# A change to a kernel

A Trainium2 kernel in Tile. Each change is traced through the code before it is run; then its result is given, and at the end why.

## The inputs

From the reference program:

~~~python
D_MODEL = 1024
BATCH = 1
SEQ = 1024
DEPTH = 2
CTX_LEN = 256
GRID_W = 64
N_MIXERS = 2
N_ATTN_LAYERS = (DEPTH + 1) // 2
N_SSD_LAYERS = DEPTH // 2
EPS = 1e-6
ATTN_HEAD_DIM = 64
ATTN_HEADS = D_MODEL // ATTN_HEAD_DIM
ATTN_KV_HEADS = 4
ATTN_GROUP = ATTN_HEADS // ATTN_KV_HEADS
ATTN_WIDTH = ATTN_HEADS * ATTN_HEAD_DIM
ATTN_KV_WIDTH = ATTN_KV_HEADS * ATTN_HEAD_DIM
ATTN_IN = 2 * ATTN_WIDTH + 2 * ATTN_KV_WIDTH
WINDOW = 128
BLOCK = 128
ROPE_BASE = 10000.0
SSD_WIDTH = 2 * D_MODEL
SSD_HEAD_DIM = 64
SSD_HEADS = SSD_WIDTH // SSD_HEAD_DIM
SSD_GROUPS = 8
SSD_HEADS_PER_GROUP = SSD_HEADS // SSD_GROUPS
SSD_STATE = 128
SSD_CONV = 5
SSD_CHUNK = 128
SSD_CONV_DIM = SSD_WIDTH + 2 * SSD_GROUPS * SSD_STATE
SSD_IN = SSD_WIDTH + SSD_CONV_DIM + 2 * SSD_HEADS
kernel_name = "hybrid_swa_ssd_diffusion_prefix"
_drawn_inputs = setup_inputs
def setup_inputs(seed: int = 0) -> dict:
    key = jax.random.key(seed)
    ks = jax.random.split(key, 20)
    f32 = jnp.float32
    nrm = lambda k, shape, s: jax.random.normal(k, shape, f32) * s
    dt0 = jnp.exp(jax.random.uniform(ks[12], (N_SSD_LAYERS, 2, SSD_HEADS), f32,
                                     math.log(1e-3), math.log(1e-1)))
    return {
        'x': nrm(ks[0], (BATCH, SEQ, D_MODEL), 1.0),
        'c': nrm(ks[1], (BATCH, D_MODEL), 1.0),
        'ctx': nrm(ks[2], (BATCH, CTX_LEN, D_MODEL), 1.0),
        'c_ctx': nrm(ks[3], (D_MODEL,), 1.0),
        'w_ada': nrm(ks[4], (DEPTH, D_MODEL, 3 * D_MODEL), 0.5 * D_MODEL ** -0.5),
        'b_ada': nrm(ks[5], (DEPTH, 3 * D_MODEL), 0.02),
        'attn_w_in': nrm(ks[6], (N_ATTN_LAYERS, D_MODEL, ATTN_IN), D_MODEL ** -0.5),
        'attn_sink': nrm(ks[7], (N_ATTN_LAYERS, ATTN_HEADS), 0.5),
        'attn_w_out': nrm(ks[8], (N_ATTN_LAYERS, ATTN_WIDTH, D_MODEL), ATTN_WIDTH ** -0.5),
        'ssd_w_in': nrm(ks[9], (N_SSD_LAYERS, D_MODEL, SSD_IN), D_MODEL ** -0.5),
        'ssd_conv_w': nrm(ks[10], (N_SSD_LAYERS, SSD_CONV, SSD_CONV_DIM), SSD_CONV ** -0.5),
        'ssd_conv_b': nrm(ks[11], (N_SSD_LAYERS, SSD_CONV_DIM), 0.02),
        'ssd_dt_bias': dt0 + jnp.log(-jnp.expm1(-dt0)),
        'ssd_a_log': jnp.log(jax.random.uniform(ks[13], (N_SSD_LAYERS, 2, SSD_HEADS), f32, 1.0, 16.0)),
        'ssd_d': 1.0 + nrm(ks[14], (N_SSD_LAYERS, SSD_HEADS), 0.1),
        'ssd_norm_w': 1.0 + nrm(ks[15], (N_SSD_LAYERS, SSD_WIDTH), 0.1),
        'ssd_w_out': nrm(ks[16], (N_SSD_LAYERS, SSD_WIDTH, D_MODEL), SSD_WIDTH ** -0.5),
        'final_norm_w': 1.0 + nrm(ks[17], (D_MODEL,), 0.1),
    }
def setup_inputs(seed=0):
    import zlib
    import numpy as np
    out = dict(_drawn_inputs(seed))
    spreads = {}
    factors = {'ctx': 3.868, 'attn_sink': 8.0, 'ssd_conv_b': 6.717, 'ssd_d': 4.949}
    for name, (base, spread) in spreads.items():
        noise = np.random.default_rng([zlib.crc32(name.encode()), seed]).standard_normal(out[name].shape)
        drawn = base * np.exp(spread * noise) if base else spread * noise
        out[name] = __import__('jax').numpy.asarray(drawn.astype(out[name].dtype))
    for name, factor in factors.items():
        out[name] = (out[name] * factor).astype(out[name].dtype)
    return out
~~~

## The kernel

This version passes the check below. Parts that the changes do not touch are left out, as marked.

~~~python
from contextlib import ExitStack
import concourse.bass as bass
import concourse.tile as tile
from concourse import mybir
from concourse._compat import with_exitstack
from concourse.masks import make_identity
F32 = mybir.dt.float32
BF16 = mybir.dt.bfloat16
F32R = mybir.dt.float32r
AF = mybir.ActivationFunctionType
ALU = mybir.AluOpType
PSUM = bass.MemoryType.PSUM
DRAM = bass.MemoryType.DRAM
P = 128
D = 1024
KT = D // P
LAT = 1024
CTX = 256
EPS = 1e-6
NEG = -1.0e30
BIG = 1.0e30
TT = [(0, 512), (512, 512), (1024, 256)]
HEADS = 16
KV = 4
HD = 64
SCALE = HD ** -0.5
G = 8
R = 4
HP = 64
NST = 128
NCH = LAT // P
NCC = CTX // P
SW = 2048
BUFS = dict(
    wr=2, wh=2, wl=2, arow=1, sqt=2, ut=3, ar=2, ah=2, al=2,
    pj=1, S=2, pt=2, pv=1,
    rope_b=2, qf=3, qh=3, ql=2, kHH=2, kLL=2, qs=2, sgt=2, sm=7, mx=2, nm=2, es=2, sums=2, ph=2, pl=2, co=1, ot=2,
    oraw=3, h1=2, wada=2, sqa=1,
    craw=3, cacc512=4, cacc256=1, bT512=2, bT256=1, cT512=3, cth2=2, xn3=3, xn2=1, bn3=3, bn2=1, sz=8, xw=2, hf=2, hb=8, bc=2, M=2, y2=1, y=2, xs=1, uT=2,
    ss=2, sk=2, dg=2, st=2, po=1, pcb=1,
)
NORM_POOL = 2
AHEAD = 1
PLP = ()
PACE = 2
_STOP = None
class Kernel:
    def __init__(self, ctx, tc, a, dump=None):
        self.ctx, self.tc, self.nc, self.a = ctx, tc, tc.nc, a
        self.dump = dump or {}
        self.n = 0
    def pool(self, name, bufs=1, space=None, ctx=None, side=None):
        kw = {} if side is None else {"side": side}
        if space is not None:
            kw["space"] = space
        if space != DRAM:
            kw["reuse_waits"] = "tile"
        return (ctx or self.ctx).enter_context(self.tc.tile_pool(name=name, bufs=bufs, **kw))
    def t(self, pool, shape, dt, tag, bufs=None):
        self.n += 1
        kw = {"bufs": bufs or BUFS.get(tag, 1)}
        return pool.tile(shape, dt, tag=tag, name=f"{tag}_{self.n}", **kw)
    def build(self):
# ... lines 64 to 76 left out
        self.h_d = [[t(self.dr, [P, n], F32, f"h{k}_{i}") for i, (_, n) in enumerate(TT)] for k in range(KT)]
        with ExitStack() as c1:
            self.load_cond(self.pool("cond", ctx=c1))
        self.layer0()
        if _STOP == "attn":
            return
        with ExitStack() as c1:
            self.psA = self.pool("psB", space=PSUM, ctx=c1)
            self.layer1(c1)
    def load_cond(self, p):
        nc, t, cp = self.nc, self.t, self.cp
        cc = t(p, [P, KT, 2], F32, "cc")
        nc.sync.dma_start(cc, self.a["cc"].rearrange("p (k c) -> p k c", k=KT))
        th = t(p, [P, KT, 2], F32, "cth")
        nc.scalar.activation(th, cc, AF.Tanh, scale=0.5)
        nc.vector.tensor_scalar_mul(cc, cc, 0.5)
        cs = t(p, [P, KT, 2], F32, "cs")
        nc.vector.scalar_tensor_tensor(cs, in0=th, scalar=1.0, in1=cc, op0=ALU.add, op1=ALU.mult)
        self.cs = t(cp, [P, KT, 4], F32R, "csr")
        nc.vector.tensor_copy(self.cs[:, :, 0:2], cs)
        nc.vector.tensor_sub(self.cs[:, :, 2:4], cs, self.cs[:, :, 0:2])
        self.bada = t(cp, [P, 2, 24], F32, "bada")
        nc.sync.dma_start(self.bada, self.a["bada"].rearrange("p (l t) -> p l t", l=2))
    def adaln_col(self, layer, n, pool, ps, g=1, raw=None):
        nc, t = self.nc, self.t
        st = {}
        def step(q):
            if q == 0:
                st["ps"] = t(ps, [P, 1024], F32, "S")[:, :512]
            if raw is None:
                w = t(pool, [P, g, 512], F32, "ar")
                nc.sync.dma_start(w, self.a["w_ada"][layer, n, q * g : (q + 1) * g].rearrange("k p c -> p k c"))
            else:
                w = raw[:, q * g : (q + 1) * g]
            h = t(pool, [P, g, 512], F32R, "ah")
            l = t(pool, [P, g, 512], F32R, "al")
            nc.scalar.copy(h, w)
            nc.vector.tensor_sub(l, w, h)
            for x in range(g):
                k = q * g + x
                nc.tensor.matmul(st["ps"][:4], self.cs[:, k, :], h[:, x], start=k == 0, stop=False)
                nc.tensor.matmul(st["ps"][:4], self.cs[:, k, :], l[:, x], start=False, stop=k == KT - 1)
        def fin():
            row = t(pool, [P, 512], F32, "arow")[:4]
            nc.scalar.copy(row, st["ps"][:4])
            mt = t(ps, [P, 512], F32, "pt")
            for j in range(4):
                nc.tensor.transpose(mt[:, 4 * j : 4 * j + 4], row[:, j * P : (j + 1) * P], self.ident[:4, :4])
            m = self.mod[layer][:, n * 4 : n * 4 + 4, :]
            mv = mt[:, :16].rearrange("p (a b) -> p a b", b=4)
            nc.vector.tensor_tensor(m, mv[:, :, 0:2], self.bada[:, layer, n * 4 : n * 4 + 4].unsqueeze(2).broadcast_to([P, 4, 2]), op=ALU.add)
            nc.vector.tensor_tensor(m, mv[:, :, 2:4], m, op=ALU.add)
            if n // 2 == 1:
                nc.vector.tensor_scalar_add(m, m, 1.0)
            if n // 2 == 2 and layer == 0:
                nc.vector.tensor_scalar_mul(m, m, 0.5)
        return [lambda q=q: step(q) for q in range(KT // g)] + [fin]
    def split_w(self, raw, shape, eng=None):
        nc = self.nc
        h = self.t(self.wp, shape, F32R, "wh")
        nc.scalar.copy(h, raw)
        l = self.t(self.wp, shape, F32R, "wl")
        (eng or nc.vector).tensor_tensor(l, raw, h, op=ALU.subtract)
        return h, l
    def load_w(self, src, kt=KT, cols=P, eng=None):
        raw = self.t(self.wp, [P, kt, cols], F32, "wr")
        self.nc.sync.dma_start(raw, src.rearrange("p (k c) -> p k c", k=kt))
        return self.split_w(raw, [P, kt, cols], eng)
    def mm3(self, ps, pairs):
        n = len(pairs)
        for i, (lh, ll, rh, rl) in enumerate(pairs):
            self.nc.tensor.matmul(ps, lh, rh, start=i == 0, stop=False)
            self.nc.tensor.matmul(ps, lh, rl, start=False, stop=False)
            self.nc.tensor.matmul(ps, ll, rh, start=False, stop=i == n - 1)
    def proj(self, pspool, w, i, tag="pj", m=P):
        return self.proj_h(pspool, [w], self.uH, self.uL, i, tag, m)
    def load_halves(self, src, eng=None):
        return [self.load_w(src[:, e * 512 : (e + 1) * 512], 4, eng=eng) for e in range(2)]
    def proj_h(self, pspool, ws, rH, rL, i, tag="pj", m=P):
        n = TT[i][1]
        e = KT // len(ws)
        ps = self.t(pspool, [P, 1024 if tag == "S" else 512], F32, tag)
        self.mm3(ps[:m, :n], [(ws[k // e][0][:, k % e, :m], ws[k // e][1][:, k % e, :m], rH[i][:, k, :], rL[i][:, k, :]) for k in range(KT)])
        return ps
    def rstd(self, pool, pspool, sq, n, width):
        nc = self.nc
        ps = self.t(pspool, [P, 512], F32, "pj")
# ... lines 164 to 179 left out
    def alloc_u(self):
        self.uH = [self.t(self.up, [P, KT, n], F32R, f"uH{i}") for i, (_, n) in enumerate(TT)]
        self.uL = [self.t(self.up, [P, KT, n], F32R, f"uL{i}") for i, (_, n) in enumerate(TT)]
    def modulate(self, layer, pool, h, i, n, k):
        nc = self.nc
        c = 0 if i < 2 else 1
        m = self.mod[layer]
        sc, sh = m[:, 8 + k, c : c + 1], m[:, k, c : c + 1]
        uh = self.uH[i][:, k, :]
        nc.scalar.activation(uh, h, AF.Identity, scale=sc, bias=sh)
        nc.vector.tensor_scalar(out=h, in0=h, scalar1=sc, scalar2=sh, op0=ALU.mult, op1=ALU.add)
        eng = nc.gpsimd if k % 4 == 3 else nc.vector
        eng.tensor_tensor(self.uL[i][:, k, :], h, uh, op=ALU.subtract)
    def xin(self, i):
        s, n = TT[i]
        return self.a["xT"][:, s : s + n] if i < 2 else self.a["ctxT"]
    def layer0(self):
        nc, t, a = self.nc, self.t, self.a
        cps = ExitStack()
        BUFS.update(S=1, pj=4)
        self.psA = self.pool("psA", space=PSUM, ctx=cps)
        NB = (LAT + CTX) // P
        self.alloc_u()
        cw = ExitStack()
        self.wp = self.pool("wq", ctx=cw)
        with ExitStack() as c1:
            self.norm0(c1)
        ckv = ExitStack()
        kvp = self.pool("kv", ctx=ckv, side="right")
        self.v = t(kvp, [P, NB, KV, 2 * HD], F32R, "v")
        self.kHH = [t(kvp, [P, LAT + CTX], F32R, f"kHH{j}") for j in range(KV)]
        self.kL = [t(kvp, [P, LAT + CTX], F32R, f"kL{x}") for x in range(KV // 2)]
        self.sel = t(kvp, [R, 2, P], F32, "sel")
        nc.sync.dma_start(self.sel, a["sel"])
        self.mask = t(kvp, [P, 1152], BF16, "mask")
        self.nsink = t(kvp, [P, HEADS], F32, "nsink")
        self.sink = t(kvp, [P, HEADS], F32, "sink")
        with ExitStack() as c1:
            p = self.pool("qp", ctx=c1)
            self.qkvg(p)
        if "u" in self.dump:
            for i, (s, n) in enumerate(TT):
                self.dump_split("u", self.uH[i], self.uL[i], i, n, s)
        cw.close()
        cps.close()
        with ExitStack() as c1:
            BUFS.update(S=2, pj=1)
            self.psA = self.pool("psT", space=PSUM, ctx=c1)
            self.attention(c1)
            BUFS.update(pj=2)
        ckv.close()
    def norm0(self, c0):
        nc, t = self.nc, self.t
        ps = self.psA
        p1 = self.pool("n0", ctx=c0, side="right")
        hs, raws = {}, {}
        def load_x(i):
            n = TT[i][1]
            hs[i] = t(p1, [P, KT, n], F32, f"hin{i}")
            src = self.xin(i).rearrange("(k p) n -> p k n", p=P)
            for e in range(2):
                nc.sync.dma_start(hs[i][:, 4 * e : 4 * e + 4], src[:, 4 * e : 4 * e + 4])
        def load_ada(n):
            raws[n] = t(p1, [P, KT, 512], F32, "wada")
            for e in range(2):
                nc.sync.dma_start(raws[n][:, 4 * e : 4 * e + 4], self.a["w_ada"][0, n, 4 * e : 4 * e + 4].rearrange("k p c -> p k c"))
        def stats(i):
            n = TT[i][1]
            pn = t(ps, [P, 512], F32, "pj")
            for k in range(KT):
                sq = t(p1, [P, n], F32, "sqt")
                nc.scalar.activation(sq, hs[i][:, k], AF.Square)
                nc.tensor.matmul(pn[:, :n], self.ones, sq, start=k == 0, stop=k == KT - 1)
            r = t(p1, [P, n], F32, "sqa")
            nc.scalar.activation(r, pn[:, :n], AF.Sqrt, bias=self.eps, scale=1.0 / D)
            nc.vector.reciprocal(r, r)
            for k in range(KT):
                nc.vector.tensor_mul(hs[i][:, k], hs[i][:, k], r)
        load_x(0)
        for n in (0, 2, 1, 3):
            load_ada(n)
        load_x(1)
        load_x(2)
        stats(0)
        for n in (0, 2, 1, 3):
            for f in self.adaln_col(0, n, p1, ps, 2, raws[n]):
                f()
        for i in range(3):
            if i:
                stats(i)
            for k in range(KT):
                self.modulate(0, p1, hs[i][:, k], i, TT[i][1], k)
    def rope(self, pool, ps, i, out):
        nc = self.nc
        s, n = TT[i]
        b = self.t(pool, [P, 512], F32, "rope_b")
        s -= self.rope_o
        nc.vector.tensor_mul(out, ps, self.cos[:, s : s + n])
        nc.vector.stream_shuffle(b, ps, mask=[(j + 16) % 32 for j in range(32)])
        nc.gpsimd.tensor_tensor(b, b, self.sin[:, s : s + n], op=ALU.mult)
        nc.vector.tensor_add(out, out, b)
    def load_rope(self, p, s, n):
        self.rope_o = s
        self.cos = self.t(p, [P, n], F32, "cos")
        self.sin = self.t(p, [P, n], F32, "sin")
        self.nc.sync.dma_start(self.cos, self.a["cos"][:, s : s + n])
        self.nc.sync.dma_start(self.sin, self.a["sin"][:, s : s + n])
# ... lines 287 to 300 left out
    def q_step(self, p, w, x, i):
        nc = self.nc
        h, l = self.qk(p, self.proj_h(self.psA, w, self.uH, self.uL, i), i)
        z = (x // 2) % 2
        for e in range(2):
            nc.sync.dma_start(self.q_d[x // 2][i][2 * (x % 2) + e, z], h[e * HD : (e + 1) * HD, :].bitcast(F32))
            nc.sync.dma_start(self.q_d[x // 2][i][2 * (x % 2) + e, 1 - z], l[e * HD : (e + 1) * HD, :].bitcast(F32))
# ... lines 308 to 310 left out
        pj = self.proj_h(self.psA, w, self.uH, self.uL, i)
# ... lines 312 to 315 left out
    def qkvg(self, p):
        nc, t, a = self.nc, self.t, self.a
        ps = self.psA
# ... lines 319 to 323 left out
        NB = (LAT + CTX) // P
# ... lines 325 to 328 left out
        for layer, n in [(0, 4), (0, 5)] + [(1, n) for n in range(6)]:
            ada += self.adaln_col(layer, n, p, ps)
        def fill(m):
            for f in ada[:m]:
                f()
            del ada[:m]
# ... lines 335 to 365 left out
    def att_front(self, p, x, i, j, b):
        nc, t = self.nc, self.t
        ps = self.psA
# ... lines 369 to 380 left out
        W = len(kb) * P
# ... lines 382 to 384 left out
        for r in range(R):
            S = t(ps, [P, 1024], F32, "S")
# ... lines 387 to 405 left out
        ps = self.psA
# ... lines 407 to 433 left out
        oh = oH[i][:, 2 * j : 2 * j + 2, o : o + P]
        nc.scalar.copy(oh, ot)
        nc.gpsimd.tensor_tensor(oL[i][:, 2 * j : 2 * j + 2, o : o + P], ot, oh, op=ALU.subtract)
    def attention(self, c0):
        nc, t, a = self.nc, self.t, self.a
        ps = self.psA
        p = self.pool("att", ctx=c0)
        BUFS.update(wr=2, wh=3, wl=3)
# ... lines 442 to 447 left out
        def q1(x):
            self.q_step(pq, self.load_halves(a["wq"][x], nc.gpsimd), x, 1)
        def g1(x):
            self.g_step(pq, self.load_halves(a["wg"][x], nc.gpsimd), x, 1)
        def out_steps(i):
            s, n = TT[i]
            c = 0 if i < 2 else 1
            st = {}
            def one(m):
                p = self.po
                w = self.load_halves(a["wo"][m], nc.gpsimd)
                h1 = t(p, [P, n], F32, "h1")
                nc.sync.dma_start(h1, self.xin(i)[m * P : (m + 1) * P, :])
                pj = self.proj_h(ps, w, oH, oL, i, "S" if i == 1 and m % 3 else "pj")
                nc.vector.scalar_tensor_tensor(h1, in0=pj[:, :n], scalar=self.mod[0][:, 16 + m, c : c + 1], in1=h1, op0=ALU.mult, op1=ALU.add)
                nc.sync.dma_start(self.h_d[m][i], h1)
                if m == 0:
                    st["acc"] = t(p, [P, n], F32, "sqa")
                    nc.scalar.activation(st["acc"], h1, AF.Square)
                else:
                    sq = t(p, [P, n], F32, "ut")
                    nc.scalar.activation(sq, h1, AF.Square)
                    nc.gpsimd.tensor_tensor(st["acc"], st["acc"], sq, op=ALU.add)
            def fin():
                p = self.po
                r = self.rstd(p, ps, st["acc"], n, D)
                self.uH[i] = t(self.up, [P, KT, n], F32R, f"uH{i}")
                self.uL[i] = t(self.up, [P, KT, n], F32R, f"uL{i}")
                for k in range(KT):
                    h = t(p, [P, n], F32, "h1")
                    nc.sync.dma_start(h, self.h_d[k][i])
                    nc.vector.tensor_mul(h, h, r)
                    self.modulate(1, p, h, i, n, k)
            return [lambda m=m: one(m) for m in range(KT)] + [fin]
        pr = [lambda x=x: q1(x) for x in range(8)] + [lambda x=x: g1(x) for x in range(8)]
        fill = {2: pr[:5], 0: pr[5:], 1: out_steps(2) + out_steps(0)}
# ... lines 484 to 503 left out
                with self.tc.high_priority(offset=-300), self.tc.issue_after(self.last[max(-len(self.last), -PACE)]):
                    fl[done[i]]()
                done[i] += 1
        for f in out_steps(1):
            f()
        BUFS.update(wr=2, wh=2, wl=2)
        if "u1" in self.dump:
            for i, (s, n) in enumerate(TT):
                self.dump_split("u1", self.uH[i], self.uL[i], i, n, s)
    def layer1(self, c0):
        with ExitStack() as c1:
            self.ssd(c1)
        with ExitStack() as c1:
            self.wp = self.pool("wso", ctx=c1)
            self.ssd_out1(self.pool("out1", ctx=c1))
    def ssd_consts(self, p, c0):
        nc, t, a = self.nc, self.t, self.a
        ps = self.psA
        T = LAT + CTX
        NT = NCH + NCC
        dr = self.dr
        self.cw = t(p, [P, 32, 5], F32, "cw")
# ... lines 526 to 541 left out
        self.eal = t(p, [P, 64, NT], F32, "eal")
        self.acs_d = t(dr, [64, LAT], F32, "acs")
        eal_d = t(dr, [1, 64, NT], F32, "eald")
        with ExitStack() as c1:
            q = self.pool("dtp", ctx=c1)
            wr = t(q, [P, KT, 64], F32, "wdt")
            nc.sync.dma_start(wr, a["w_dt"].rearrange("p (k c) -> p k c", k=KT))
            wh = t(q, [P, KT, 64], F32R, "wdth")
            nc.scalar.copy(wh, wr)
            wl = t(q, [P, KT, 64], F32R, "wdtl")
            nc.vector.tensor_sub(wl, wr, wh)
            db = t(q, [64, 1], F32, "db")
            nc.sync.dma_start(db, a["dt_bias"])
            al = t(q, [64, 1], F32, "al")
            nc.sync.dma_start(al, a["a_log"])
            nc.scalar.activation(al, al, AF.Exp)
            nc.vector.tensor_scalar_mul(al, al, -1.0)
            dt = t(q, [64, T], F32, "dt")
            for i, (s, n) in enumerate(TT):
                pj = self.proj(ps, (wh, wl), i, m=64)
                nc.scalar.activation(dt[:, s : s + n], pj[:64, :n], AF.Identity, bias=db)
            w1 = t(q, [64, T], F32, "w1")
            w2 = t(q, [64, T], F32, "w2")
            w3 = t(q, [64, T], F32, "w3")
            nc.vector.scalar_tensor_tensor(w1, in0=dt, scalar=-1.0, in1=dt, op0=ALU.mult, op1=ALU.min)
            nc.scalar.activation(w1, w1, AF.Exp)
            nc.vector.tensor_scalar_add(w2, w1, 1.0)
# ... lines 569 to 572 left out
            nc.vector.tensor_mul(w1, w1, w3)
            nc.vector.tensor_add(w1, w1, w2)
            nc.vector.scalar_tensor_tensor(dt, in0=dt, scalar=0.0, in1=w1, op0=ALU.max, op1=ALU.add)
            ln = t(q, [64, T], F32, "ln")
            nc.vector.tensor_scalar_max(ln, dt, 1.0e-38)
            nc.scalar.activation(ln, ln, AF.Ln)
            da = w1
            nc.vector.tensor_scalar(out=da, in0=dt, scalar1=al, scalar2=None, op0=ALU.mult)
            keep = w2
            nc.vector.memset(keep, 1.0)
            kv = keep.rearrange("p (c n) -> p c n", n=P)
            nc.vector.memset(kv[:32, :, 0:1], 0.0)
            nc.vector.memset(kv[32:, :, P - 1 : P], 0.0)
            acs = w3
            nc.vector.tensor_tensor_scan(out=acs[:32], data0=keep[:32], data1=da[:32], initial=0.0, op0=ALU.mult, op1=ALU.add)
            nc.vector.tensor_tensor_scan(out=acs[32:, ::-1], data0=keep[32:, ::-1], data1=da[32:, ::-1], initial=0.0, op0=ALU.mult, op1=ALU.add)
            nc.sync.dma_start(self.acs_d, acs[:, :LAT])
            av = acs.rearrange("p (c n) -> p c n", n=P)
            tot = t(q, [64, NT], F32, "tot")
            nc.vector.tensor_copy(tot[:32], av[:32, :, P - 1])
            nc.vector.tensor_copy(tot[32:], av[32:, :, 0])
            et = t(q, [64, NT], F32, "et")
            nc.scalar.activation(et, tot, AF.Exp)
            nc.sync.dma_start(eal_d[0], et)
            nc.sync.dma_start(self.eal, eal_d.broadcast_to([P, 64, NT]))
            nc.vector.tensor_sub(ln, ln, acs)
            dd = w1
            nc.vector.tensor_sub(dd.rearrange("p (c n) -> p c n", n=P), tot.unsqueeze(2).broadcast_to([64, NT, P]), av)
            nc.scalar.activation(dd, dd, AF.Exp)
            nc.vector.tensor_mul(dd, dd, dt)
            nc.scalar.activation(acs, acs, AF.Exp)
            for c in range(NT):
                sl = slice(c * P, (c + 1) * P)
                pt = t(ps, [P, 512], F32, "pt")
                nc.tensor.transpose(pt[:, 0:64], dd[:, sl], self.ident[:64, :64])
                nc.scalar.copy(self.dtdec[:, c, :], pt[:, 0:64])
# ... lines 609 to 613 left out
                    nc.scalar.copy(self.vf[:, c, :], pt[:, 128:160])
                    nc.vector.tensor_sub(self.dl[:, c, :], pt[:, 160:192], self.vf[:, c, :])
                    nc.scalar.copy(self.dtb[:, c, :], pt[:, 224:256])
    def conv(self, p, ps, x, tts, pout, tag, use=None):
        nc, t = self.nc, self.t
        w = self.load_w(self.a["w_x"][x])
        raws, outs = {}, {}
        def taps(i):
            n = TT[i][1]
            raw = raws[i]
            acc = t(pout, [P, n], F32, f"{tag}{n}")
            nc.scalar.activation(acc, raw[:, 2 : 2 + n], AF.Identity, scale=self.cw[:, x, 2:3], bias=self.cb[:, x : x + 1])
            for j in (0, 1, 3, 4):
                nc.vector.scalar_tensor_tensor(acc, in0=raw[:, j : j + n], scalar=self.cw[:, x, j : j + 1], in1=acc, op0=ALU.mult, op1=ALU.add)
            th = t(p, [P, 512], F32, "cth2")[:, :n]
            nc.scalar.activation(th, acc, AF.Tanh)
            nc.vector.scalar_tensor_tensor(acc, in0=th, scalar=1.0, in1=acc, op0=ALU.add, op1=ALU.mult)
            outs[i] = acc
            if use is not None:
                use(i, acc)
        for i in tts:
            n = TT[i][1]
            raw = raws[i] = t(p, [P, 516], F32, "craw")
            pj = self.proj(ps, w, i)
            nc.scalar.copy(raw[:, 2 : 2 + n], pj[:, :n])
            if i != 1:
                nc.gpsimd.memset(raw[:, 0:2], 0.0)
            else:
                nc.gpsimd.tensor_copy(raw[:, 0:2], raws[0][:, 512:514])
                nc.gpsimd.tensor_copy(raws[0][:, 514:516], raw[:, 2:4])
            if i != 0:
                nc.gpsimd.memset(raw[:, 2 + n : 4 + n], 0.0)
                if i == 1:
                    taps(0)
                taps(i)
        return outs
    def ssd(self, c0):
        nc, t, a = self.nc, self.t, self.a
        ps = self.psA
        self.uN_d = [t(self.dr, [2, P, P * NCH], F32, f"uN{g}") for g in range(G)]
        self.wp = self.pool("ws", ctx=c0)
        self.ssd_consts(self.pool("ssdc", ctx=c0), c0)
        cf = ExitStack()
        pf = self.pool("front", ctx=cf, side="right")
        p = self.pool("scan", ctx=c0)
        GR = [(0, 4), (4, 4), (8, 2)]
        def toknat(dst, o):
            def use(i, acc):
                m = GR[i][1]
                pt = t(ps, [P, 512], F32, "pt")
                for x in range(m):
                    nc.tensor.transpose(pt[:, x * P : (x + 1) * P], acc[:, x * P : (x + 1) * P], self.ident)
                nc.scalar.copy(dst[i][:, :, o : o + P], pt[:, : m * P].rearrange("p (c n) -> p c n", n=P))
            return use
        def front(g):
            tts = (2, 0, 1) if g == 0 else (0, 1, 2)
            xn = [t(p, [P, m, R * HP], F32, f"xn{min(m, 3)}") for _, m in GR]
# ... lines 671 to 687 left out
        def scan(g, xn, bn, bT, cT, szs):
            X = lambda c: xn[c // 4][:, c % 4, :]
            B = lambda c: bn[c // 4][:, c % 4, :]
            def hd(d):
                return slice(32 * d + 4 * g, 32 * d + 4 * g + 4)
            def state(c, d):
                xw = t(p, [P, R, HP], F32, "xw")
                nc.gpsimd.tensor_tensor(xw, X(c).rearrange("p (r h) -> p r h", r=R),
                                        self.dtdec[:, c, hd(d)].unsqueeze(2).broadcast_to([P, R, HP]), op=ALU.mult)
                st = t(ps, [P, 256], F32, "st")
                nc.tensor.matmul(st, B(c), xw.rearrange("p r h -> p (r h)"), start=True, stop=True)
                return st
            def step(h, c, d, tag):
                st = state(c, d)
                hn = t(p, [P, R, HP], F32, tag)
                nc.gpsimd.tensor_tensor(hn, h, self.eal[:, hd(d), c].unsqueeze(2).broadcast_to([P, R, HP]), op=ALU.mult)
                nc.vector.tensor_add(hn, hn, st.rearrange("p (r h) -> p r h", r=R))
                return hn
            hs = []
            for d in range(2):
                first, second = (8, 9) if d == 0 else (9, 8)
                st = state(first, d)
                h = t(p, [P, R, HP], F32, "hf")
                nc.scalar.copy(h, st.rearrange("p (r h) -> p r h", r=R))
                hs.append(step(h, second, d, "hf" if d == 0 else "hb"))
            hb = {NCH - 1: hs[1]}
# ... lines 714 to 716 left out
            for c in range(NCH):
                cs = slice(c * P, (c + 1) * P)
                ch = slice(c % 4 * P, (c % 4 + 1) * P)
                bc = t(p, [P, 2, R, P], F32, "bc")
                for d in range(2):
                    nc.sync.dma_start(bc[:, d], self.acs_d[hd(d), cs].unsqueeze(0).broadcast_to([P, R, P]))
                nc.gpsimd.affine_select(out=bc[:, 0], in_=bc[:, 0], pattern=[[0, R], [1, P]], compare_op=ALU.is_ge, fill=BIG, base=0, channel_multiplier=-1)
                nc.gpsimd.affine_select(out=bc[:, 1], in_=bc[:, 1], pattern=[[0, R], [-1, P]], compare_op=ALU.is_gt, fill=BIG, base=0, channel_multiplier=1)
                M = t(p, [P, R, P], F32, "M")
                for r in range(R):
                    hr = 4 * g + r
                    nc.vector.scalar_tensor_tensor(M[:, r], in0=bc[:, 1, r], scalar=self.dl[:, c, hr : hr + 1], in1=bc[:, 0, r], op0=ALU.add, op1=ALU.min)
                    nc.scalar.activation(M[:, r], M[:, r], AF.Exp, bias=self.vf[:, c, hr : hr + 1])
                pcb = t(ps, [P, P], F32, "pcb")
                nc.tensor.matmul(pcb, bT[c // 4][:, ch], cT[c // 4][:, ch], start=True, stop=True)
                nc.vector.tensor_tensor(M, M, pcb.unsqueeze(1).broadcast_to([P, R, P]), op=ALU.mult)
                xs = t(p, [P, R, HP], F32, "xs")
                dg = t(p, [P, 1], F32, "dg")
                nc.vector.tensor_tensor_reduce(out=xs.rearrange("p r h -> p (r h)")[:, :P], in0=pcb, in1=self.ident, scale=1.0, scalar=0.0, op0=ALU.mult, op1=ALU.add, accum_out=dg)
                sk = t(p, [P, R], F32, "sk")
                nc.vector.scalar_tensor_tensor(sk, in0=self.dtb[:, c, 4 * g : 4 * g + 4], scalar=dg, in1=self.dsk[:, 4 * g : 4 * g + 4], op0=ALU.mult, op1=ALU.add)
                po = t(ps, [P, 512], F32, "po")
                nc.tensor.matmul(po[:, :256], cT[c // 4][:, ch], hf.rearrange("p r h -> p (r h)"), start=True, stop=True)
# ... lines 740 to 742 left out
                    nc.tensor.matmul(yd[:, r * HP : (r + 1) * HP], M[:, r], X(c)[:, r * HP : (r + 1) * HP], start=True, stop=True)
                if c < NCH - 1:
                    hf = step(hf, c, 0, "hf")
                y2 = t(p, [P, 2, R, HP], F32, "y2")
                nc.vector.tensor_tensor(y2, po.rearrange("p (d r h) -> p d r h", d=2, r=R),
                                        self.eacs[:, c, :].rearrange("p (d q) -> p d q", d=2)[:, :, 4 * g : 4 * g + 4].unsqueeze(3).broadcast_to([P, 2, R, HP]), op=ALU.mult)
                y = t(p, [P, R, HP], F32, "y")
                nc.gpsimd.tensor_tensor(xs, X(c).rearrange("p (r h) -> p r h", r=R), sk.unsqueeze(2).broadcast_to([P, R, HP]), op=ALU.mult)
                nc.gpsimd.tensor_tensor(y, y2[:, 0], y2[:, 1], op=ALU.add)
                nc.gpsimd.tensor_tensor(y, y, xs, op=ALU.add)
                nc.vector.tensor_add(y, y, yd.rearrange("p (r h) -> p r h", r=R))
                yf = y.rearrange("p r h -> p (r h)")
                nc.vector.tensor_mul(yf, yf, szs[c])
                ss = t(p, [P, 1], F32, "ss")
                nc.scalar.activation(y2[:, 0].rearrange("p r h -> p (r h)"), yf, AF.Square, scale=1.0 / 16.0, accum_out=ss)
                nc.gpsimd.tensor_scalar(out=ss, in0=ss, scalar1=4.0 * EPS, scalar2=None, op0=ALU.add)
                nc.gpsimd.tensor_tensor(ss, ss, self.half, op=ALU.pow)
                nc.vector.tensor_scalar_mul(yf, yf, ss)
                pt = t(ps, [P, 512], F32, "pt")
                uT = t(p, [P, 2, P], F32, "uT")
                for e in range(2):
                    nc.tensor.transpose(pt[:, e * P : (e + 1) * P], yf[:, e * P : (e + 1) * P], self.ident)
                    nc.scalar.activation(uT[:, e], pt[:, e * P : (e + 1) * P], AF.Copy, scale=self.nw[:, 2 * g + e : 2 * g + e + 1])
# ... lines 766 to 772 left out
        self.ssd_out0(po)
    def out_tail(self, p, i, h2, fw, st):
        nc, t, a = self.nc, self.t, self.a
        pn = t(self.psA, [P, 512], F32, "pj")
        nc.tensor.matmul(pn, self.ones, st, start=True, stop=True)
        r = t(p, [P, 512], F32, "sqa")
        nc.scalar.activation(r, pn, AF.Sqrt, bias=self.eps, scale=1.0 / D)
# ... lines 780 to 791 left out
    def out_split(self, p, uH, uL, k, i):
        nc = self.nc
        o = self.t(p, [P, 512], F32, "oraw")
        nc.sync.dma_start(o, self.uN_d[k // 2][k % 2, :, 512 * i : 512 * i + 512])
        nc.scalar.copy(uH[k // 8][:, k % 8, :], o)
        nc.vector.tensor_sub(uL[k // 8][:, k % 8, :], o, uH[k // 8][:, k % 8, :])
    def ssd_out0(self, p):
        nc, t, a = self.nc, self.t, self.a
        ps = self.psA
# ... lines 801 to 803 left out
        uL = [t(self.up, [P, KT, 512], F32R, f"uL{e}") for e in range(2)]
# ... lines 805 to 827 left out
    def ssd_out1(self, p):
        nc, t, a = self.nc, self.t, self.a
        ps = self.psA
        uH = [t(p, [P, KT, 512], F32R, f"oH{e}") for e in range(2)]
        uL = [t(p, [P, KT, 512], F32R, f"oL{e}") for e in range(2)]
        for k in range(16):
            self.out_split(p, uH, uL, k, 1)
        acc = t(p, [P, 512], F32, "sqa")
        h2 = []
        for m in range(KT):
            w = [self.load_w(a["w_so"][m, e]) for e in range(2)]
            h = t(p, [P, 512], F32, "h2", bufs=KT)
            nc.sync.dma_start(h, self.h_d[m][1])
            pj = t(ps, [P, 512], F32, "pj")
            self.mm3(pj, [(w[k // 8][0][:, k % 8, :], w[k // 8][1][:, k % 8, :], uH[k // 8][:, k % 8, :], uL[k // 8][:, k % 8, :]) for k in range(16)])
            nc.vector.scalar_tensor_tensor(h, in0=pj, scalar=self.mod[1][:, 16 + m, 0:1], in1=h, op0=ALU.mult, op1=ALU.add)
            self.out_stats(p, h, m, acc)
            h2.append(h)
        self.out_tail(p, 1, h2, self.fw, acc)
# ... lines 847 to 855 left out
def body(ctx, tc, a, dump=None):
    k = Kernel(ctx, tc, a, dump)
    k.build()
# ... lines 859 to 875 left out
    def tiles(w, cols=P):
        k, n = w.shape
        return np.ascontiguousarray(w.reshape(k // P, P, n // cols, cols).transpose(2, 1, 0, 3)).reshape(n // cols, P, -1)
# ... lines 879 to 891 left out
    d["wo"] = tiles(i["attn_w_out"][0][perm])
# ... lines 893 to 908 left out
    d["w_dt"] = tiles(w[:, SW + 4096 :], 64)[0]
# ... lines 910 to 918 left out
def kernel(**inputs):
# ... lines 920 to 924 left out
    a = {n: nc.dram_tensor(n, x.shape, mybir.dt.from_np(x.dtype), kind="ExternalInput").ap() for n, x in arrays.items()}
    a["out"] = nc.dram_tensor("out", (D, LAT), F32, kind="ExternalOutput").ap()
# ... lines 927 to 930 left out
OPTS=dict(schedule_with_timeline_sim=True)
~~~

## The check

Each version is built for the chip and then run in the instruction-level simulator with its race detector on. The run must end, and the outputs must be finite and agree with the reference within bounds. A version can fail by a data race, a semaphore race, a deadlock, NaN or inf, wrong values, a read of memory that it has not written, or a refusal by the build. The simulator fills memory that was never written with NaN and refuses most reads of bytes that still belong to an earlier tile. Tile gives a tile its slot at its first write; tiles of one tag take their slots in the order in which the code first writes them, while other ready work may be reordered; a deadlock over slots is found when the kernel is built.

## Change 1, to the kernel above

~~~diff
--- before.py
+++ after.py
@@ -35,7 +35,7 @@
     wr=2, wh=2, wl=2, arow=1, sqt=2, ut=3, ar=2, ah=2, al=2,
     pj=1, S=2, pt=2, pv=1,
     rope_b=2, qf=3, qh=3, ql=2, kHH=2, kLL=2, qs=2, sgt=2, sm=7, mx=2, nm=2, es=2, sums=2, ph=2, pl=2, co=1, ot=2,
-    oraw=3, h1=2, wada=2, sqa=1,
+    oraw=3, h1=2, h1k=8, wada=2, sqa=1,
     craw=3, cacc512=4, cacc256=1, bT512=2, bT256=1, cT512=3, cth2=2, xn3=3, xn2=1, bn3=3, bn2=1, sz=8, xw=2, hf=2, hb=8, bc=2, M=2, y2=1, y=2, xs=1, uT=2,
     ss=2, sk=2, dg=2, st=2, po=1, pcb=1,
 )
@@ -79,6 +79,8 @@
             self.load_cond(self.pool("cond", ctx=c1))
         self.layer0()
         if _STOP == "attn":
+            self.cdt.close()
+            self.cf.close()
             return
         with ExitStack() as c1:
             self.psA = self.pool("psB", space=PSUM, ctx=c1)
@@ -180,16 +182,15 @@
     def alloc_u(self):
         self.uH = [self.t(self.up, [P, KT, n], F32R, f"uH{i}") for i, (_, n) in enumerate(TT)]
         self.uL = [self.t(self.up, [P, KT, n], F32R, f"uL{i}") for i, (_, n) in enumerate(TT)]
-    def modulate(self, layer, pool, h, i, n, k):
+    def modulate(self, layer, h, r, i, k):
         nc = self.nc
         c = 0 if i < 2 else 1
         m = self.mod[layer]
         sc, sh = m[:, 8 + k, c : c + 1], m[:, k, c : c + 1]
         uh = self.uH[i][:, k, :]
-        nc.scalar.activation(uh, h, AF.Identity, scale=sc, bias=sh)
-        nc.vector.tensor_scalar(out=h, in0=h, scalar1=sc, scalar2=sh, op0=ALU.mult, op1=ALU.add)
-        eng = nc.gpsimd if k % 4 == 3 else nc.vector
-        eng.tensor_tensor(self.uL[i][:, k, :], h, uh, op=ALU.subtract)
+        nc.vector.scalar_tensor_tensor(h, in0=h, scalar=sc, in1=r, op0=ALU.mult, op1=ALU.mult)
+        nc.scalar.activation(uh, h, AF.Identity, bias=sh)
+        nc.vector.scalar_tensor_tensor(self.uL[i][:, k, :], in0=h, scalar=sh, in1=uh, op0=ALU.add, op1=ALU.subtract)
     def xin(self, i):
         s, n = TT[i]
         return self.a["xT"][:, s : s + n] if i < 2 else self.a["ctxT"]
@@ -225,9 +226,8 @@
         with ExitStack() as c1:
             BUFS.update(S=2, pj=1)
             self.psA = self.pool("psT", space=PSUM, ctx=c1)
-            self.attention(c1)
+            self.attention(c1, ckv)
             BUFS.update(pj=2)
-        ckv.close()
     def norm0(self, c0):
         nc, t = self.nc, self.t
         ps = self.psA
@@ -253,22 +253,21 @@
             r = t(p1, [P, n], F32, "sqa")
             nc.scalar.activation(r, pn[:, :n], AF.Sqrt, bias=self.eps, scale=1.0 / D)
             nc.vector.reciprocal(r, r)
-            for k in range(KT):
-                nc.vector.tensor_mul(hs[i][:, k], hs[i][:, k], r)
+            return r
         load_x(0)
         for n in (0, 2, 1, 3):
             load_ada(n)
         load_x(1)
         load_x(2)
-        stats(0)
+        r = stats(0)
         for n in (0, 2, 1, 3):
             for f in self.adaln_col(0, n, p1, ps, 2, raws[n]):
                 f()
         for i in range(3):
             if i:
-                stats(i)
+                r = stats(i)
             for k in range(KT):
-                self.modulate(0, p1, hs[i][:, k], i, TT[i][1], k)
+                self.modulate(0, hs[i][:, k], r, i, k)
     def rope(self, pool, ps, i, out):
         nc = self.nc
         s, n = TT[i]
@@ -434,7 +433,7 @@
         oh = oH[i][:, 2 * j : 2 * j + 2, o : o + P]
         nc.scalar.copy(oh, ot)
         nc.gpsimd.tensor_tensor(oL[i][:, 2 * j : 2 * j + 2, o : o + P], ot, oh, op=ALU.subtract)
-    def attention(self, c0):
+    def attention(self, c0, ckv):
         nc, t, a = self.nc, self.t, self.a
         ps = self.psA
         p = self.pool("att", ctx=c0)
@@ -456,7 +455,9 @@
             def one(m):
                 p = self.po
                 w = self.load_halves(a["wo"][m], nc.gpsimd)
-                h1 = t(p, [P, n], F32, "h1")
+                h1 = t(self.o1, [P, n], F32, "h1k") if i == 1 else t(p, [P, n], F32, "h1")
+                if i == 1:
+                    st[m] = h1
                 nc.sync.dma_start(h1, self.xin(i)[m * P : (m + 1) * P, :])
                 pj = self.proj_h(ps, w, oH, oL, i, "S" if i == 1 and m % 3 else "pj")
                 nc.vector.scalar_tensor_tensor(h1, in0=pj[:, :n], scalar=self.mod[0][:, 16 + m, c : c + 1], in1=h1, op0=ALU.mult, op1=ALU.add)
@@ -474,10 +475,12 @@
                 self.uH[i] = t(self.up, [P, KT, n], F32R, f"uH{i}")
                 self.uL[i] = t(self.up, [P, KT, n], F32R, f"uL{i}")
                 for k in range(KT):
-                    h = t(p, [P, n], F32, "h1")
-                    nc.sync.dma_start(h, self.h_d[k][i])
-                    nc.vector.tensor_mul(h, h, r)
-                    self.modulate(1, p, h, i, n, k)
+                    if i == 1:
+                        h = st[k]
+                    else:
+                        h = t(p, [P, n], F32, "h1")
+                        nc.sync.dma_start(h, self.h_d[k][i])
+                    self.modulate(1, h, r, i, k)
             return [lambda m=m: one(m) for m in range(KT)] + [fin]
         pr = [lambda x=x: q1(x) for x in range(8)] + [lambda x=x: g1(x) for x in range(8)]
         fill = {2: pr[:5], 0: pr[5:], 1: out_steps(2) + out_steps(0)}
@@ -504,8 +507,15 @@
                 with self.tc.high_priority(offset=-300), self.tc.issue_after(self.last[max(-len(self.last), -PACE)]):
                     fl[done[i]]()
                 done[i] += 1
-        for f in out_steps(1):
-            f()
+        ckv.close()
+        self.cf = ExitStack()
+        self.pf = self.pool("front", ctx=self.cf, side="right")
+        self.cdt = ExitStack()
+        self.pdt = self.pool("dtp", ctx=self.cdt, side="right")
+        with ExitStack() as c1:
+            self.o1 = self.pool("o1", ctx=c1, side="right")
+            for f in out_steps(1):
+                f()
         BUFS.update(wr=2, wh=2, wl=2)
         if "u1" in self.dump:
             for i, (s, n) in enumerate(TT):
@@ -516,10 +526,9 @@
         with ExitStack() as c1:
             self.wp = self.pool("wso", ctx=c1)
             self.ssd_out1(self.pool("out1", ctx=c1))
-    def ssd_consts(self, p, c0):
+    def ssd_consts(self, p):
         nc, t, a = self.nc, self.t, self.a
         ps = self.psA
-        T = LAT + CTX
         NT = NCH + NCC
         dr = self.dr
         self.cw = t(p, [P, 32, 5], F32, "cw")
@@ -542,27 +551,31 @@
         self.eal = t(p, [P, 64, NT], F32, "eal")
         self.acs_d = t(dr, [64, LAT], F32, "acs")
         eal_d = t(dr, [1, 64, NT], F32, "eald")
-        with ExitStack() as c1:
-            q = self.pool("dtp", ctx=c1)
-            wr = t(q, [P, KT, 64], F32, "wdt")
-            nc.sync.dma_start(wr, a["w_dt"].rearrange("p (k c) -> p k c", k=KT))
-            wh = t(q, [P, KT, 64], F32R, "wdth")
-            nc.scalar.copy(wh, wr)
-            wl = t(q, [P, KT, 64], F32R, "wdtl")
-            nc.vector.tensor_sub(wl, wr, wh)
-            db = t(q, [64, 1], F32, "db")
-            nc.sync.dma_start(db, a["dt_bias"])
-            al = t(q, [64, 1], F32, "al")
-            nc.sync.dma_start(al, a["a_log"])
-            nc.scalar.activation(al, al, AF.Exp)
-            nc.vector.tensor_scalar_mul(al, al, -1.0)
-            dt = t(q, [64, T], F32, "dt")
-            for i, (s, n) in enumerate(TT):
-                pj = self.proj(ps, (wh, wl), i, m=64)
-                nc.scalar.activation(dt[:, s : s + n], pj[:64, :n], AF.Identity, bias=db)
-            w1 = t(q, [64, T], F32, "w1")
-            w2 = t(q, [64, T], F32, "w2")
-            w3 = t(q, [64, T], F32, "w3")
+        q = self.pdt
+        wr = t(q, [P, KT, 64], F32, "wdt")
+        nc.sync.dma_start(wr, a["w_dt"].rearrange("p (k c) -> p k c", k=KT))
+        wh = t(q, [P, KT, 64], F32R, "wdth")
+        nc.scalar.copy(wh, wr)
+        wl = t(q, [P, KT, 64], F32R, "wdtl")
+        nc.vector.tensor_sub(wl, wr, wh)
+        db = t(q, [64, 1], F32, "db")
+        nc.sync.dma_start(db, a["dt_bias"])
+        al = t(q, [64, 1], F32, "al")
+        nc.sync.dma_start(al, a["a_log"])
+        nc.scalar.activation(al, al, AF.Exp)
+        nc.vector.tensor_scalar_mul(al, al, -1.0)
+        keep = t(q, [64, 4, P], F32, "keep")
+        nc.vector.memset(keep, 1.0)
+        nc.vector.memset(keep[:32, :, 0:1], 0.0)
+        nc.vector.memset(keep[32:, :, P - 1 : P], 0.0)
+        keep = keep.rearrange("p c n -> p (c n)")
+        for i in (2, 0, 1):
+            s, n = TT[i]
+            nb = n // P
+            c0 = s // P
+            pj = self.proj(ps, (wh, wl), i, m=64)
+            dt, w1, w2, w3, ln = [t(q, [64, 512], F32, x)[:, :n] for x in ("dt", "w1", "w2", "w3", "ln")]
+            nc.scalar.activation(dt, pj[:64, :n], AF.Identity, bias=db)
             nc.vector.scalar_tensor_tensor(w1, in0=dt, scalar=-1.0, in1=dt, op0=ALU.mult, op1=ALU.min)
             nc.scalar.activation(w1, w1, AF.Exp)
             nc.vector.tensor_scalar_add(w2, w1, 1.0)
@@ -573,36 +586,31 @@
             nc.vector.tensor_mul(w1, w1, w3)
             nc.vector.tensor_add(w1, w1, w2)
             nc.vector.scalar_tensor_tensor(dt, in0=dt, scalar=0.0, in1=w1, op0=ALU.max, op1=ALU.add)
-            ln = t(q, [64, T], F32, "ln")
             nc.vector.tensor_scalar_max(ln, dt, 1.0e-38)
             nc.scalar.activation(ln, ln, AF.Ln)
             da = w1
             nc.vector.tensor_scalar(out=da, in0=dt, scalar1=al, scalar2=None, op0=ALU.mult)
-            keep = w2
-            nc.vector.memset(keep, 1.0)
-            kv = keep.rearrange("p (c n) -> p c n", n=P)
-            nc.vector.memset(kv[:32, :, 0:1], 0.0)
-            nc.vector.memset(kv[32:, :, P - 1 : P], 0.0)
             acs = w3
-            nc.vector.tensor_tensor_scan(out=acs[:32], data0=keep[:32], data1=da[:32], initial=0.0, op0=ALU.mult, op1=ALU.add)
-            nc.vector.tensor_tensor_scan(out=acs[32:, ::-1], data0=keep[32:, ::-1], data1=da[32:, ::-1], initial=0.0, op0=ALU.mult, op1=ALU.add)
-            nc.sync.dma_start(self.acs_d, acs[:, :LAT])
+            nc.vector.tensor_tensor_scan(out=acs[:32], data0=keep[:32, :n], data1=da[:32], initial=0.0, op0=ALU.mult, op1=ALU.add)
+            nc.vector.tensor_tensor_scan(out=acs[32:, ::-1], data0=keep[32:, :n][:, ::-1], data1=da[32:, ::-1], initial=0.0, op0=ALU.mult, op1=ALU.add)
+            if i < 2:
+                nc.sync.dma_start(self.acs_d[:, s : s + n], acs)
             av = acs.rearrange("p (c n) -> p c n", n=P)
-            tot = t(q, [64, NT], F32, "tot")
+            tot = t(q, [64, 4], F32, "tot")[:, :nb]
             nc.vector.tensor_copy(tot[:32], av[:32, :, P - 1])
             nc.vector.tensor_copy(tot[32:], av[32:, :, 0])
-            et = t(q, [64, NT], F32, "et")
+            et = t(q, [64, 4], F32, "et")[:, :nb]
             nc.scalar.activation(et, tot, AF.Exp)
-            nc.sync.dma_start(eal_d[0], et)
-            nc.sync.dma_start(self.eal, eal_d.broadcast_to([P, 64, NT]))
+            nc.sync.dma_start(eal_d[0][:, c0 : c0 + nb], et)
             nc.vector.tensor_sub(ln, ln, acs)
             dd = w1
-            nc.vector.tensor_sub(dd.rearrange("p (c n) -> p c n", n=P), tot.unsqueeze(2).broadcast_to([64, NT, P]), av)
+            nc.vector.tensor_sub(dd.rearrange("p (c n) -> p c n", n=P), tot.unsqueeze(2).broadcast_to([64, nb, P]), av)
             nc.scalar.activation(dd, dd, AF.Exp)
             nc.vector.tensor_mul(dd, dd, dt)
             nc.scalar.activation(acs, acs, AF.Exp)
-            for c in range(NT):
-                sl = slice(c * P, (c + 1) * P)
+            for b in range(nb):
+                c = c0 + b
+                sl = slice(b * P, (b + 1) * P)
                 pt = t(ps, [P, 512], F32, "pt")
                 nc.tensor.transpose(pt[:, 0:64], dd[:, sl], self.ident[:64, :64])
                 nc.scalar.copy(self.dtdec[:, c, :], pt[:, 0:64])
@@ -614,6 +622,7 @@
                     nc.scalar.copy(self.vf[:, c, :], pt[:, 128:160])
                     nc.vector.tensor_sub(self.dl[:, c, :], pt[:, 160:192], self.vf[:, c, :])
                     nc.scalar.copy(self.dtb[:, c, :], pt[:, 224:256])
+        nc.sync.dma_start(self.eal, eal_d.broadcast_to([P, 64, NT]))
     def conv(self, p, ps, x, tts, pout, tag, use=None):
         nc, t = self.nc, self.t
         w = self.load_w(self.a["w_x"][x])
@@ -652,10 +661,11 @@
         ps = self.psA
         self.uN_d = [t(self.dr, [2, P, P * NCH], F32, f"uN{g}") for g in range(G)]
         self.wp = self.pool("ws", ctx=c0)
-        self.ssd_consts(self.pool("ssdc", ctx=c0), c0)
-        cf = ExitStack()
-        pf = self.pool("front", ctx=cf, side="right")
-        p = self.pool("scan", ctx=c0)
+        self.ssd_consts(self.pool("ssdc", ctx=c0))
+        self.cdt.close()
+        cf, pf = self.cf, self.pf
+        ps2 = self.pool("scan", ctx=c0)
+        p = self.pool("sfront", ctx=c0)
         GR = [(0, 4), (4, 4), (8, 2)]
         def toknat(dst, o):
             def use(i, acc):
@@ -691,7 +701,7 @@
             def hd(d):
                 return slice(32 * d + 4 * g, 32 * d + 4 * g + 4)
             def state(c, d):
-                xw = t(p, [P, R, HP], F32, "xw")
+                xw = t(ps2, [P, R, HP], F32, "xw")
                 nc.gpsimd.tensor_tensor(xw, X(c).rearrange("p (r h) -> p r h", r=R),
                                         self.dtdec[:, c, hd(d)].unsqueeze(2).broadcast_to([P, R, HP]), op=ALU.mult)
                 st = t(ps, [P, 256], F32, "st")
@@ -699,7 +709,7 @@
                 return st
             def step(h, c, d, tag):
                 st = state(c, d)
-                hn = t(p, [P, R, HP], F32, tag)
+                hn = t(ps2, [P, R, HP], F32, tag)
                 nc.gpsimd.tensor_tensor(hn, h, self.eal[:, hd(d), c].unsqueeze(2).broadcast_to([P, R, HP]), op=ALU.mult)
                 nc.vector.tensor_add(hn, hn, st.rearrange("p (r h) -> p r h", r=R))
                 return hn
@@ -707,7 +717,7 @@
             for d in range(2):
                 first, second = (8, 9) if d == 0 else (9, 8)
                 st = state(first, d)
-                h = t(p, [P, R, HP], F32, "hf")
+                h = t(ps2, [P, R, HP], F32, "hf")
                 nc.scalar.copy(h, st.rearrange("p (r h) -> p r h", r=R))
                 hs.append(step(h, second, d, "hf" if d == 0 else "hb"))
             hb = {NCH - 1: hs[1]}
@@ -717,12 +727,12 @@
             for c in range(NCH):
                 cs = slice(c * P, (c + 1) * P)
                 ch = slice(c % 4 * P, (c % 4 + 1) * P)
-                bc = t(p, [P, 2, R, P], F32, "bc")
+                bc = t(ps2, [P, 2, R, P], F32, "bc")
                 for d in range(2):
                     nc.sync.dma_start(bc[:, d], self.acs_d[hd(d), cs].unsqueeze(0).broadcast_to([P, R, P]))
                 nc.gpsimd.affine_select(out=bc[:, 0], in_=bc[:, 0], pattern=[[0, R], [1, P]], compare_op=ALU.is_ge, fill=BIG, base=0, channel_multiplier=-1)
                 nc.gpsimd.affine_select(out=bc[:, 1], in_=bc[:, 1], pattern=[[0, R], [-1, P]], compare_op=ALU.is_gt, fill=BIG, base=0, channel_multiplier=1)
-                M = t(p, [P, R, P], F32, "M")
+                M = t(ps2, [P, R, P], F32, "M")
                 for r in range(R):
                     hr = 4 * g + r
                     nc.vector.scalar_tensor_tensor(M[:, r], in0=bc[:, 1, r], scalar=self.dl[:, c, hr : hr + 1], in1=bc[:, 0, r], op0=ALU.add, op1=ALU.min)
@@ -730,10 +740,10 @@
                 pcb = t(ps, [P, P], F32, "pcb")
                 nc.tensor.matmul(pcb, bT[c // 4][:, ch], cT[c // 4][:, ch], start=True, stop=True)
                 nc.vector.tensor_tensor(M, M, pcb.unsqueeze(1).broadcast_to([P, R, P]), op=ALU.mult)
-                xs = t(p, [P, R, HP], F32, "xs")
-                dg = t(p, [P, 1], F32, "dg")
+                xs = t(ps2, [P, R, HP], F32, "xs")
+                dg = t(ps2, [P, 1], F32, "dg")
                 nc.vector.tensor_tensor_reduce(out=xs.rearrange("p r h -> p (r h)")[:, :P], in0=pcb, in1=self.ident, scale=1.0, scalar=0.0, op0=ALU.mult, op1=ALU.add, accum_out=dg)
-                sk = t(p, [P, R], F32, "sk")
+                sk = t(ps2, [P, R], F32, "sk")
                 nc.vector.scalar_tensor_tensor(sk, in0=self.dtb[:, c, 4 * g : 4 * g + 4], scalar=dg, in1=self.dsk[:, 4 * g : 4 * g + 4], op0=ALU.mult, op1=ALU.add)
                 po = t(ps, [P, 512], F32, "po")
                 nc.tensor.matmul(po[:, :256], cT[c // 4][:, ch], hf.rearrange("p r h -> p (r h)"), start=True, stop=True)
@@ -743,23 +753,23 @@
                     nc.tensor.matmul(yd[:, r * HP : (r + 1) * HP], M[:, r], X(c)[:, r * HP : (r + 1) * HP], start=True, stop=True)
                 if c < NCH - 1:
                     hf = step(hf, c, 0, "hf")
-                y2 = t(p, [P, 2, R, HP], F32, "y2")
+                y2 = t(ps2, [P, 2, R, HP], F32, "y2")
                 nc.vector.tensor_tensor(y2, po.rearrange("p (d r h) -> p d r h", d=2, r=R),
                                         self.eacs[:, c, :].rearrange("p (d q) -> p d q", d=2)[:, :, 4 * g : 4 * g + 4].unsqueeze(3).broadcast_to([P, 2, R, HP]), op=ALU.mult)
-                y = t(p, [P, R, HP], F32, "y")
+                y = t(ps2, [P, R, HP], F32, "y")
                 nc.gpsimd.tensor_tensor(xs, X(c).rearrange("p (r h) -> p r h", r=R), sk.unsqueeze(2).broadcast_to([P, R, HP]), op=ALU.mult)
                 nc.gpsimd.tensor_tensor(y, y2[:, 0], y2[:, 1], op=ALU.add)
                 nc.gpsimd.tensor_tensor(y, y, xs, op=ALU.add)
                 nc.vector.tensor_add(y, y, yd.rearrange("p (r h) -> p r h", r=R))
                 yf = y.rearrange("p r h -> p (r h)")
                 nc.vector.tensor_mul(yf, yf, szs[c])
-                ss = t(p, [P, 1], F32, "ss")
+                ss = t(ps2, [P, 1], F32, "ss")
                 nc.scalar.activation(y2[:, 0].rearrange("p r h -> p (r h)"), yf, AF.Square, scale=1.0 / 16.0, accum_out=ss)
                 nc.gpsimd.tensor_scalar(out=ss, in0=ss, scalar1=4.0 * EPS, scalar2=None, op0=ALU.add)
                 nc.gpsimd.tensor_tensor(ss, ss, self.half, op=ALU.pow)
                 nc.vector.tensor_scalar_mul(yf, yf, ss)
                 pt = t(ps, [P, 512], F32, "pt")
-                uT = t(p, [P, 2, P], F32, "uT")
+                uT = t(ps2, [P, 2, P], F32, "uT")
                 for e in range(2):
                     nc.tensor.transpose(pt[:, e * P : (e + 1) * P], yf[:, e * P : (e + 1) * P], self.ident)
                     nc.scalar.activation(uT[:, e], pt[:, e * P : (e + 1) * P], AF.Copy, scale=self.nw[:, 2 * g + e : 2 * g + e + 1])
~~~

### Trace

1. The hunks, in order.
- `BUFS` gains `h1k=8`. `build` closes `cdt` and `cf` on the `_STOP` path.
- `modulate` takes `r`, drops `pool` and `n`, and becomes three instructions: Vector, Scalar, Vector.
- `layer0` passes `ckv` into `attention` and no longer closes it.
- `norm0`: `stats` returns `r` (tag `sqa`) instead of multiplying.
- `out_steps`: for i == 1, `h1` comes from `self.o1`, tag `h1k`, is kept in `st[m]` and is reused in `fin`.
- End of `attention`: `ckv.close()`, then right-side pools `front`, `dtp` and `o1`.
- `ssd_consts`: one pass over 1280 columns becomes three passes of 256, 512 and 512. `keep` gets its own tile, `acs_d` and `eal_d` are written in slices, and the `eal` load moves to the end.
- `ssd`: `dtp` closes after the consts, `cf`/`pf` come from `self`, and `p` splits into `ps2` (pool `scan`) and `p` (pool `sfront`).

2. `modulate` arithmetic. Old: h·r, then uh = round(h·sc + sh), then uL = (h·sc + sh) − uh. New: `in0=h, scalar=sc, in1=r, op0=ALU.mult, op1=ALU.mult` gives h·sc·r. Then `activation(uh, h, AF.Identity, bias=sh)` gives round(h + sh), and the last line gives (h + sh) − uh. The functions agree up to fp32 rounding, and uL absorbs whatever uh rounds away. The old code changed h in place after the activation; the new code changes it before, and the activation reads the changed h. That order is right.

3. Operand legality. All operands are in SBUF: h and r are F32, `sc` and `sh` are [P,1] columns of `mod`, and uh is F32R. The old subtract already mixed F32 h with F32R uh into an F32R output. The Vector engine holds two tensor streams plus a pointer scalar, and all start at partition 0, so the Trainium skill's quadrant hazard does not arise.

4. Life of `r` in `norm0`. Tag `sqa` has one slot. `r = stats(0)` is now read after the adaln steps. Is it overwritten first? The next `sqa` write is `stats(1)`, which comes in code after the eight `modulate(0, ..., 0, k)` calls. Trip i=0 uses r0, i=1 writes and uses r1, i=2 writes and uses r2. The `arow`, `ah` and `al` tags are separate. Each `r` is last read before the next is first written, so the single slot turns over without a cycle. No later reader of `hs` expects the product with r.

5. `h1k`. For i=1 the m loop writes eight tiles into eight slots, 8 × 2048 = 16384 bytes. Each is DMA-loaded, updated from `pj`, stored to `h_d[m][1]`, squared, and kept. In `fin`, `h = st[k]` is overwritten in place by `modulate`. Can that overtake the store or the square? Both are recorded readers of the same tile, and Tile orders a write after them. `st` keys are "acc" and 0..7, so nothing clashes. `h_d[m][1]` is still written for `ssd_out1`. The steps for i=2 and i=0 run earlier without touching `self.o1`, which does not exist then; the conditional expression evaluates it only for i == 1.

6. Closing `ckv` early. The tiles in `kvp` are `v`, `kHH`, `kL`, `sel`, `mask`, `nsink` and `sink`. `out_steps(1)` reads `oH`, `oL`, `wo`, `mod`, `po` and `wp`. `kvp` is a local of `layer0` not stored on `self`, so `attention` could not have drawn `oH` or `oL` from it. New tiles over the old bytes wait for releases of the old tiles. Whether some pool opened in `attention` also sits on the right above `kv` is in left-out lines; the printed `att` pool has no side, and nothing printed shows one.

7. Stack order on the right: front, dtp, o1 open in that order. `o1` closes with its `with`, `cdt` closes after `ssd_consts`, and `cf` closes in `ssd` as before, its closing line being left out. That is last-in, first-out. The `att` pools leave from the other side.

8. Space. The freed `kv` is v 20480, kHH 20480, kL 10240, sel 1024, mask 2304, sinks 128: 54656 bytes. New: o1 16384; dtp has 3 × 2048 for weights, 5 × 2048 for dt, w1, w2, w3 and ln, and 2048 for keep, which is 18432 plus small columns. About 34.9 KiB of the old 53.4 KiB is used, leaving some 19 KiB for `front`. What `front` holds is in left-out lines; if it is craw (6192), cth2 (4096) and cacc (9216), that is 19504, and the sum with small tiles is about 54.5 KB, just under. The total of the left side cannot be formed.

9. `ssd_consts` windows. i=2: s=1024, n=256, nb=2, c0=8, blocks 8 and 9. i=0: c0=0, blocks 0..3. i=1: c0=4, blocks 4..7. `eal_d[0][:, c0 : c0 + nb]` covers all ten columns, and the broadcast load follows all three in code, so the DRAM tile's dependences order it. `acs_d` gets columns 0..511 and 512..1023; the ctx columns were not stored before either. `eal`'s first reader is in `scan`, after.

10. The scans. `keep` is 0 at each block's first column on partitions 0..31 and at its last column on 32..63, so the sum restarts per 128 block and splitting at 512 or 256 loses no carry. For n=256, `keep[32:, :n][:, ::-1]` starts at column 255, which is 0, and meets 127, also 0. `da[32:, ::-1]` starts at column 255 too. All three align. Previously `keep` was w2 after its last use; now w2 is not overwritten, so the left-out log lines see what they saw before.

11. Slots of dt, w1, w2, w3, ln, tot and et: one each across three passes. Pass 2's `activation(dt, pj...)` waits for pass 1's dt readers, the multiply among them, all earlier in code. `pj` and `pt` rings release on reads within the pass. `al` has tag count 2 but a single tile. No wait points forward. The transposes use `sl` with local b and store at global c; the middle lines 609 to 613 are left out, but `sl` is the index defined for them. Removed names `T` and the old `c0` parameter appear in no printed later line; left-out lines 526 to 541 cannot be checked for them.

12. `ssd` split. `ps2` is an SBUF pool despite its name; PSUM stays `ps`. All printed scan tags move together: xw, hf/hb, bc, M, xs, dg, sk, y2, y, ss, uT. `hf` is allocated from `ps2` both in the d loop and in `step`, so its ring of two stays a single ring. xn stays in `p`. Left-out tiles drawn from `p` still find a live pool.

13. Weighing. No printed line yields an unordered access, a stale read or wrong arithmetic. The riskiest new access is `fin` rewriting `st[k]` in place while its DMA store to `h_d` may be outstanding; tile dependence tracking on `h1k` closes it. The remaining risk is a build refusal, from space or pool order in left-out lines. The forecast is that the version passes.

Verdict before the run: it passes the check (chance of passing: 78 in 100).

### Result

The version passed the check.

## Why change 1 passed

A near version deadlocked:

~~~text
DeadlockException: Deadlock detected!
Tile uH2_4295_19596 (needed by I-19597, InstDMACopy from kernel.py::821) is waiting for a slot of tag 'uH2' of pool 'u' (bufs=1); all of that tag's slots are held by uH2_1759_7118.
Tile h1k_2140_8562 (needed by I-8563, InstDMACopy from kernel.py::459) is waiting for a slot of tag 'h1k' of pool 'o1' (bufs=1); all of that tag's slots are held by h1k_2131_8519.
Tile uL2_4324_19825 (needed by I-19826, InstDMACopy from kernel.py::821) is waiting for a slot of tag 'uL2' of pool 'u' (bufs=1); all of that tag's slots are held by uL2_1760_7119.
[cut]
~~~

From that version to this one:

~~~diff
--- before.py
+++ after.py
@@ -36,5 +36,5 @@
     pj=1, S=2, pt=2, pv=1,
     rope_b=2, qf=3, qh=3, ql=2, kHH=2, kLL=2, qs=2, sgt=2, sm=7, mx=2, nm=2, es=2, sums=2, ph=2, pl=2, co=1, ot=2,
-    oraw=3, h1=2, wada=2, sqa=1,
+    oraw=3, h1=2, h1k=8, wada=2, sqa=1,
     craw=3, cacc512=4, cacc256=1, bT512=2, bT256=1, cT512=3, cth2=2, xn3=3, xn2=1, bn3=3, bn2=1, sz=8, xw=2, hf=2, hb=8, bc=2, M=2, y2=1, y=2, xs=1, uT=2,
     ss=2, sk=2, dg=2, st=2, po=1, pcb=1,
@@ -80,4 +80,6 @@
         self.layer0()
         if _STOP == "attn":
+            self.cdt.close()
+            self.cf.close()
             return
         with ExitStack() as c1:
~~~

The easiest place to break is `h1 = t(self.o1, [P, n], F32, "h1k")` with `st[m] = h1`. For i = 1 the eight steps `one(0)` to `one(7)` each write one such tile, and none is finished with until `fin` runs `h = st[k]` and `modulate`. All eight are therefore alive together. `t` sets the ring by `bufs or BUFS.get(tag, 1)`, so `h1k=8` gives each its own slot.

The near version lacks that entry, so the tag falls to 1. Its message says so: `h1k_2140_8562` waits on pool `o1` `(bufs=1)`, held by `h1k_2131_8519`. The names differ by 9, exactly the tiles one `one(m)` makes (six weight tiles, `h1k`, `pj`, `sqa` or `ut`), so these are consecutive m, likely 0 and 1. The holder's last access is in `fin`, after the remaining `one` steps, which include the waiting load.

The `uH2` and `uL2` lines are likely downstream: their holders' readers sit in later work that never gets scheduled.

The rule comes from the code and the message: a slot returns only after its tile's last access. The other differing hunk is under `if _STOP == "attn":`, and `_STOP = None` makes it inert.

On a chip. No chip run of this version is shown, and a pass in the simulator leaves that open.

The trace in hindsight. The forecast was right. Step 5 decided it: "eight tiles into eight slots", 8 × 2048 = 16384 bytes, is the true count. It did not ask what fewer slots would do, and step 13 ranked the in-place rewrite of `st[k]` as riskiest instead of the ring.

Step 8 is false in "About 34.9 KiB": 16384 + 18432 = 34816 bytes is 34.0 KiB, and the small tiles `db`, `al`, `tot` and `et` do not add 0.9 KiB.

Step 8's contents of `front`, step 6's and step 7's side of the `att` pools, and step 11's unseen uses of `T` rested on left-out lines or a guess. The pass settles space, pool order and undefined names for the build and simulator.

To carry over. When a change keeps a loop's tiles alive for a later step instead of reloading them, count the tiles alive at once against the tag's slots, and check that the tag has an entry where the default is one slot.
